# Two transformer blocks with mixed attention, routed experts and feed-forward

A Trainium2 kernel in Tile, and a series of changes to it. Each change is traced through the code, then its result is given.

The kernel holds 512 tokens as four 128-row tiles, normalises them with `normed`, transposes them on TensorE and keeps the activations that `mm3` multiplies as a high and a low F32R part, so that `mm3` forms one product from three matmuls. Most weights stream through raw tiles (`wraw`, `rx`, `rx2`) and are split into high and low tiles, mostly `whi` and `wlo`, by ScalarE and VectorE. PSUM is used as eight banks: two `mm`, two `tp`, and four in a pool that `four_banks` opens. The routed experts gather 96 rows each from `xn_d`, run gate, up and down products, and add their result into `xa_d` by an accumulating scatter; the rows of an expert beyond the first 96 go through a dynamic loop. Dependencies between tiles are tracked from their reads and writes, and the `order` calls add scheduling edges without a wait.

## The inputs

The reference program's inputs, by name, type and shape:

~~~text
x: float32 [1, 512, 1024]
ln1_g: float32 [1, 1024]
w_in: float32 [1, 1024, 5632]
w_branch_sb: float32 [1, 512, 1024]
w_branch_hg: float32 [1, 512, 1024]
hg_norm_g: float32 [1, 512]
hg_lb_logits: float32 [2, 512]
w_out: float32 [1, 1024, 1024]
ln2_g: float32 [1, 1024]
w_router_group: float32 [1, 1024, 4]
b_router_group: float32 [1, 4]
w_router_expert: float32 [1, 1024, 16]
b_router_expert: float32 [1, 16]
w_exp_gate: float32 [1, 16, 1024, 512]
w_exp_up: float32 [1, 16, 1024, 512]
w_exp_down: float32 [1, 16, 512, 1024]
final_g: float32 [1024]
mem_2: float32 [1, 256, 1024]
norm_mix_2: float32 [1, 1024]
w_in_2: float32 [1, 1024, 3584]
diff_q_gain_2: float32 [1, 64]
diff_k_gain_2: float32 [1, 64]
diff_lambda_2: float32 [1, 4, 64]
diff_subln_2: float32 [1, 128]
group_scale_2: float32 [1, 1024]
w_out_2: float32 [1, 1024, 1024]
norm_x_2: float32 [1, 1024]
norm_mem_2: float32 [1, 1024]
xq_2: float32 [1, 1024, 1024]
xkv_2: float32 [1, 1024, 2048]
xq_gain_2: float32 [1, 256]
xk_gain_2: float32 [1, 256]
xo_2: float32 [1, 1024, 1024]
norm_ffn_2: float32 [1, 1024]
w_gate_2: float32 [1, 1024, 2816]
w_up_2: float32 [1, 1024, 2816]
w_down_2: float32 [1, 2816, 1024]
~~~

## The kernel

This version passes the check below. Parts that the changes do not touch are left out, as marked.

~~~python
import math
from contextlib import ExitStack
import numpy as np
import concourse.bass as bass
import concourse.tile as tile
from concourse import mybir
F32 = mybir.dt.float32
F32R = mybir.dt.float32r
BF = mybir.dt.bfloat16
U8 = mybir.dt.uint8
I32 = mybir.dt.int32
AF = mybir.ActivationFunctionType
OP = mybir.AluOpType
AX = mybir.AxisListType.X
PSUM = bass.MemoryType.PSUM
DRAM = bass.MemoryType.DRAM
D = 1024
S = 512
NT = 4
EPS = 1e-6
NEG = -1e30
NEXP = 16
HID = 2816
CAP = 96
OVER = 10
NSL = 12
NRX = 8
# ... lines 28 to 68 left out
CONSTS, OFF = shape_constants()
def bcast_row(ap, n):
    return bass.AP(tensor=ap.tensor, offset=ap.offset, ap=[[0, 128], [1, n]])
def body(tc, a, out):
    nc = tc.nc
    V, A, T, G = nc.vector, nc.scalar, nc.tensor, nc.gpsimd
    es = ExitStack()
    def pool(name, bufs, side=None, space=None, stack=None):
        kw = {}
        if side:
            kw["side"] = side
        if space is not None:
            kw["space"] = space
        return (stack or es).enter_context(tc.tile_pool(name=name, bufs=bufs, **kw))
    def order(later, earlier):
        tc.add_manual_dep(later.ins, earlier.ins.name,
                          mybir.DependencyInfo(mybir.DependencyClass.NoSync, mybir.DependencyReason.DATA),
                          reason="order")
    cp = pool("cp", 1)
    sp = pool("sp", 2)
    wp = pool("wp", 1)
    hp = pool("hp", 1)
    ps = pool("ps", 1, space=PSUM)
    dp = pool("dp", 1, space=DRAM)
    banks = [ExitStack(), None]
    def four_banks(name, pairs=0):
        banks[0].close()
        banks[1] = (pool(name, 1, space=PSUM, stack=banks[0]), 4 - 2 * pairs, pairs)
    four_banks("at0")
    def psum(tag, name="ps"):
        if tag == "at":
            return banks[1][0].tile([128, 512], F32, name=name, tag="at", bufs=banks[1][1])
        return ps.tile([128, 512], F32, name=name, tag=tag, bufs=2)
    def psum2(tag="at2"):
        return banks[1][0].tile([128, 2, 512], F32, name=tag, tag=tag, bufs=banks[1][2])
    def new_hT():
        return (hp.tile([128, 8, S], F32R, name="hTh"), hp.tile([128, 8, S], F32R, name="hTl"))
    x_in = a["x"][0]
    st1 = ExitStack()
    jp = pool("j1", 2, side="right", stack=st1)
    ini = ExitStack()
    ip = pool("ip", 1, side="right", stack=ini)
    csm = ip.tile([128, CONSTS["c_small"].shape[1]], F32, name="csm")
    def gain_row(n):
        g = sp.tile([128, D], F32, name="gain", bufs=1)
        nc.scalar.dma_start(g, bcast_row(a[n], D))
        return g
    xin = [jp.tile([128, D], F32, name="xin", bufs=4) for _ in range(NT)]
    g1 = sp.tile([128, D], F32, name="gain", bufs=1)
    nc.sync.dma_start(xin[0], x_in[0:128, :])
    nc.sync.dma_start(g1, bcast_row(a["ln1_g"], D))
    nc.scalar.dma_start(csm[:, :128], a["c_small"][:, :128])
    raw0 = []
    for t in range(1, NT):
        nc.sync.dma_start(xin[t], x_in[t * 128:(t + 1) * 128, :])
        if t > 1:
            raw0.append(wp.tile([128, 8, 128], F32, name="wraw", tag="wraw", bufs=3))
            c0 = 2048 + (t - 2) * 128
            nc.sync.dma_start(raw0[-1], a["w_in"][0][:, c0:c0 + 128].rearrange("(k p) c -> p k c", p=128))
    nc.sync.dma_start(csm[:, 128:], a["c_small"][:, 128:])
    def cs(n):
        o, w = OFF[n]
        return csm[:, o:o + w]
    epsc = cp.tile([128, 1], F32, name="epsc")
    V.memset(epsc, EPS)
    onec = cp.tile([128, 1], F32, name="onec")
    V.memset(onec, 1.0)
    def ln_exp_tables():
        return tc.keep_in_program_order(A.preload_act_table_set("natural_log_exp_and_others"))
    ln_exp_tables()
    ident = cp.tile([128, 128], F32, name="ident")
    V.tensor_copy(ident, cs("ident"))
    CE = 1024
    def split(src, nk, ncol, raw=None, after=None, new=None, tags=(("whi", 4), ("wlo", 4))):
        if raw is not None:
            w = raw
        else:
            w = new(nk, ncol) if new else wp.tile([128, nk, ncol], F32, name="wraw", tag="wraw", bufs=3)
            nc.sync.dma_start(w, src)
        hi, lo = (wp.tile([128, nk, ncol], F32R, name=t, tag=t, bufs=n) for t, n in tags)
        i1 = A.copy(hi, w)
        i2 = V.tensor_sub(lo, w, hi.bitcast(F32))
        if after:
            order(i1, after[0])
            order(i2, after[1])
        last_split[:] = [i1, i2]
        return hi, lo
    last_split = []
    def load(w2, k0, nk, c0, ncol, after=None, new=None):
        return split(w2[k0 * 128:(k0 + nk) * 128, c0:c0 + ncol].rearrange("(k p) c -> p k c", p=128), nk, ncol,
                     after=after, new=new)
    def parts(x):
        return [q if isinstance(q, list) else [q[:, k, :] for k in range(q.shape[1])] for q in x]
    def mm3(o, lh, ll, rh, rl, first, last):
        T.matmul(o, lh, rh, start=first, stop=False)
        T.matmul(o, lh, rl, start=False, stop=False)
        T.matmul(o, ll, rh, start=False, stop=last)
    def ws(w2, nk, c0, ntile, x, n, evac, lead=0, raws=()):
        xh, xl = parts(x)
        per = CE // (nk * 128)
        got = []
        for j in range(ntile):
            if j % per == 0:
                if j // per < len(raws):
                    got = [split(None, nk, per * 128, raws[j // per])]
                else:
                    got = [load(w2, 0, nk, c0 + j * 128, min(per, ntile - j) * 128)]
            wh, wl = got[0]
            cc = slice((j % per) * 128, (j % per) * 128 + 128)
            if j < lead:
                if j == 0:
                    firsts = []
                o = psum("mm")
                firsts.append((o, wh, wl, cc))
                if j == lead - 1:
                    for hf in range(2):
                        t0, t1 = hf * n // 2, (hf + 1) * n // 2
                        for o, wh, wl, cc in firsts:
                            for k in range(nk):
                                mm3(o[:, t0:t1], wh[:, k, cc], wl[:, k, cc], xh[k][:, t0:t1], xl[k][:, t0:t1],
                                    k == 0, k == nk - 1)
                    for i, f in enumerate(firsts):
                        evac(i, f[0][:, :n])
                continue
            o = psum("mm")
            for k in range(nk):
                mm3(o[:, :n], wh[:, k, cc], wl[:, k, cc], xh[k][:, :n], xl[k][:, :n], k == 0, k == nk - 1)
            evac(j, o[:, :n])
    def ts(w2, nk, c0, ntok, x, evac, by_token=True, tag="mm", after=None, korder=None, new=None):
        xh, xl = parts(x)
        kk = CE // 512
        ks = korder or list(range(0, nk, kk))
        def part(o, w, k0, t):
            wh, wl = w
            for k in range(kk):
                mm3(o, xh[k0 + k][:, t * 128:(t + 1) * 128], xl[k0 + k][:, t * 128:(t + 1) * 128],
                    wh[:, k, :], wl[:, k, :], k0 == ks[0] and k == 0, k0 == ks[-1] and k == kk - 1)
        if by_token:
            ch = [load(w2, k0, kk, c0, 512, after, new) for k0 in ks]
            for t in range(ntok):
                o = psum(tag)
                for k0, w in zip(ks, ch):
                    part(o, w, k0, t)
                evac(t, o)
        else:
            o = [psum(tag[t] if isinstance(tag, list) else tag) for t in range(ntok)]
            for k0 in ks:
                w = load(w2, k0, kk, c0, 512, after, new)
                for t in range(ntok):
                    part(o[t], w, k0, t)
            for t in range(ntok):
                evac(t, o[t])
    def hilo(hi, lo, src):
        A.copy(hi, src)
        last_lo[:] = [V.tensor_sub(lo, src, hi.bitcast(F32))]
    last_lo = []
    def normed(xrow, g, p, pre=None):
        ss = sp.tile([128, 1], F32, name="ss", bufs=4)
        lr = sp.tile([128, 1], F32, name="lnr", bufs=4)
        q = sp.tile([128, 1], F32, name="rstd", bufs=4)
        j = p.tile([128, D], F32, name="hn", bufs=2)
        if pre is None:
            A.activation(j, xrow, AF.Square, accum_out=ss)
        else:
            A.activation(j[:, 512:], xrow[:, 512:], AF.Square, accum_out=ss)
        A.activation(lr, ss, AF.Ln, bias=epsc if pre is None else pre, scale=1.0 / D)
        A.activation(q, lr, AF.Exp, scale=-0.5)
        h = p.tile([128, D], F32, name="hn", bufs=2)
        for c in (0, 512):
            V.scalar_tensor_tensor(h[:, c:c + 512], xrow[:, c:c + 512], q, g[:, c:c + 512], op0=OP.mult, op1=OP.mult)
        return h
    def half_ss(xrow, p):
        ss = sp.tile([128, 1], F32, name="ss", bufs=4)
        j = p.tile([128, 512], F32, name="hj", bufs=1)
        A.activation(j, xrow[:, :512], AF.Square, accum_out=ss)
        pre = sp.tile([128, 1], F32, name="pre", bufs=4)
        V.tensor_scalar(pre, ss, 1.0 / D, EPS, op0=OP.mult, op1=OP.add)
        return pre
    def transposed(h, t, put, tag="tp"):
        for c0 in (0, 4):
            o = psum(tag).rearrange("p (c t) -> p c t", c=4)
            for c in range(4):
                T.transpose(o[:, c, :], h[:, (c0 + c) * 128:(c0 + c + 1) * 128], ident)
            put(c0, t, o)
    def put_hT(hT):
        def f(c0, t, o):
            hilo(hT[0][:, c0:c0 + 4, t * 128:(t + 1) * 128], hT[1][:, c0:c0 + 4, t * 128:(t + 1) * 128], o)
        return f
    def rms_bcast(m, n, p, w=S, rbufs=2, name="rb"):
        q = p.tile([128, S], F32, name=name, bufs=rbufs)[:, :w]
        A.activation(q, m, AF.Ln, bias=epsc, scale=1.0 / n)
        A.activation(q, q, AF.Exp, scale=-0.5)
        return q
    def sums(tag, ones, *sq):
        w = sq[0].shape[1]
        m = psum2()[:, 0, :w] if tag == "at2" else psum(tag)[:, :w]
        for i, q in enumerate(sq):
            T.matmul(m, ones, q, start=(i == 0), stop=(i == len(sq) - 1))
        return m
    hT = new_hT()
    for t in range(NT):
        transposed(normed(xin[t], g1, jp), t, put_hT(hT))
    ones64r = cp.tile([128, 128], F32R, name="ones64r")
    order(V.tensor_copy(ones64r, cs("ones64")), last_lo[0])
    ones64 = ones64r.bitcast(F32)
    eid = cp.tile([128, 16], F32, name="eid")
    order(V.tensor_copy(eid, cs("eid")), last_lo[0])
    spare = cp.tile([128, 1], F32, name="spare")
    order(V.tensor_copy(spare, cs("spare")), last_lo[0])
    rows = ip.tile([128, 128], F32, name="rows")
    G.memset(rows, 0.0)
    RO = {}
    r = 0
    for n, cnt in (("hg_norm_g", 4), ("hg_lb_logits", 8), ("group_scale_2", 8), ("xq_gain_2", 2),
                   ("xk_gain_2", 2), ("diff_subln_2", 1)):
        RO[n] = r
        ap = a[n]
        nc.gpsimd.dma_start(rows[r:r + cnt, :], bass.AP(tensor=ap.tensor, offset=ap.offset, ap=[[128, cnt], [1, 128]]))
        r += cnt
    for n in ("diff_q_gain_2", "diff_k_gain_2"):
        RO[n] = r
        ap = a[n]
        nc.gpsimd.dma_start(rows[r:r + 1, :], bass.AP(tensor=ap.tensor, offset=ap.offset, ap=[[0, 1], [0, 2], [1, 64]]))
        r += 1
    pr = psum("tp")
    T.transpose(pr[:, :128], rows, ident)
    cols = cp.tile([128, 128], F32, name="cols")
    order(V.tensor_copy(cols, pr[:, :128]), last_lo[0])
    def col(n, i=0):
        return cols[:, RO[n] + i:RO[n] + i + 1]
    identb = cp.tile([128, 128], BF, name="identb")
    order(V.tensor_copy(identb, ident), last_lo[0])
    negsb = cp.tile([128, 128], BF, name="negsb")
    order(V.tensor_copy(negsb, cs("neg_sb")), last_lo[0])
    negdf = cp.tile([128, 128], F32, name="negdf")
    order(V.tensor_copy(negdf, cs("neg_df")), last_lo[0])
    strictb = cp.tile([128, 128], BF, name="strictb")
    order(V.tensor_copy(strictb, cs("strict")), last_lo[0])
    slotb = cp.tile([128, 128], BF, name="slotb")
    order(V.tensor_copy(slotb, cs("slot")), last_lo[0])
    tokb = cp.tile([128, NT, 3], BF, name="tokb")
    order(V.tensor_copy(tokb, cs("tok").rearrange("p (b c) -> p b c", c=3)), last_lo[0])
    onesb = cp.tile([128, 128], BF, name="onesb")
    G.memset(onesb, 1.0)
    tri = cp.tile([128, 128], F32R, name="tri")
    order(V.tensor_copy(tri, cs("tri")), last_lo[0])
    onesr = cp.tile([128, 128], F32R, name="onesr")
# ... lines 316 to 319 left out
    lbt = cp.tile([128, 5, 4], F32, name="lbt")
# ... lines 321 to 329 left out
    lv = ip.tile([128, 4, 64], F32, name="lv")
    nc.gpsimd.dma_start(lv, bcast_row(a["diff_lambda_2"], 256).rearrange("p (i d) -> p i d", i=4))
    lp = ip.tile([128, 2, 64], F32, name="lp")
    lv2 = lv.rearrange("p (i j) d -> p i j d", j=2)
    order(V.tensor_mul(lp, lv2[:, :, 0, :], lv2[:, :, 1, :]), last_lo[0])
    ls = cp.tile([128, 2], F32, name="ls")
    V.reduce_sum(ls, lp, axis=AX)
    A.activation(ls, ls, AF.Exp)
    lam = cp.tile([128, 1], F32, name="lam")
    V.scalar_tensor_tensor(lam, ls[:, 0:1], 0.2, ls[:, 1:2], op0=OP.add, op1=OP.subtract)
    gdf = cp.tile([128, 4], F32, name="gdf")
    V.tensor_scalar(gdf, cols[:, RO["group_scale_2"] + 4:RO["group_scale_2"] + 8], col("diff_subln_2"), 1.0 - 0.2,
                    op0=OP.mult, op1=OP.mult)
    gq8 = cp.tile([128, 1], F32, name="gq8")
# ... lines 344 to 348 left out
    yhg = [yp.tile([128, 4, S], F32R, name=f"yhg{i}") for i in range(2)]
    ysb = [yp.tile([128, 4, S], F32R, name=f"ysb{i}") for i in range(2)]
    slp = pool("slp", 1, stack=at)
    mask = yp.tile([128, S], F32, name="mask")
    G.memset(mask[:, 128:], 0.0)
    V.tensor_copy(mask[:, :128], negsb)
    def slot(name):
        return slp.tile([128, S], F32, name=name, tag="sl", bufs=NSL)
    def slots2(name):
        return slp.tile([128, 2, S], F32, name=name, tag="sl2", bufs=4)
# ... lines 359 to 361 left out
    segf = hg.tile([128, S], F32, name="lf", bufs=1)
    nc.scalar.dma_start(segf, a["c_big"][:, 0:S])
    seg = hg.tile([128, S], BF, name="seg")
    V.tensor_copy(seg, segf)
    mk = hg.tile([128, 5, 8, 64], U8, name="mk")
    mf = hg.tile([128, S], F32, name="lf", bufs=1)[:, :320]
# ... lines 368 to 370 left out
    hgt = hg.tile([128, 4, S], F32, name="hgt")
    def ev_f(t, o):
        s = slot("hk")
        hk[t] = s
        A.activation(s, o, AF.Sigmoid)
        V.tensor_scalar(s, s, oml[:, t:t + 1], lb[:, t:t + 1], op0=OP.mult, op1=OP.add)
    def ev_q(t, o):
        hqq[t] = slots2("hq")
        for h in range(2):
            q = hqq[t][:, h, :]
            hq[2 * t + h] = q
            G.memset(q[64 - 64 * h:128 - 64 * h, :], 0.0)
            A.activation(q[64 * h:64 * h + 64, :], o[64 * h:64 * h + 64, :], AF.Silu)
    def ev_g(t, o):
        A.copy(hgt[:, t, :], o)
    def ev_i(t, o):
        hv[t] = slot("hv")
        A.copy(hv[t], o)
# ... lines 389 to 391 left out
    for t in range(4):
        lf = hg.tile([128, S], F32, name="lf", bufs=1)
# ... lines 394 to 401 left out
    KT = [hg.tile([128, S], F32, name=f"KT{i}") for i in range(2)]
    QT = [hg.tile([128, 2, 256], F32, name=f"QT{i}") for i in range(2)]
    ST = [hg.tile([128, 3, 128], F32, name=f"ST{i}") for i in range(2)]
    for z in KT + QT + ST:
        G.memset(z, 0.0)
    def halves(ap, m):
        return ap.rearrange("p (g h i) -> p g h i", h=2, i=m)
    def blocks(ap):
        return ap.rearrange("p (b t) -> p b t", b=4)
    turn = [0]
    def hgrn_pair(t):
        std = hg.tile([128, 2, 4, 128], F32, name="std", bufs=2)
# ... lines 414 to 421 left out
        for lev, m in enumerate((1, 2, 4, 8, 16, 32, 64)):
            i = turn[0] % 2
            turn[0] += 1
            K_, Q_ = KT[i], QT[i]
            ng = S // (2 * m)
            cv = halves(cum, m)
            e = hg.tile([128, S], F32, name="e", bufs=2)
# ... lines 429 to 458 left out
        e = hg.tile([128, S], F32, name="e", bufs=2)
# ... lines 460 to 463 left out
        dec = hg.tile([128, 2, 1], F32, name="dec", bufs=2)
        A.activation(dec, blocks(cum)[:, 1:3, 127:128], AF.Exp)
        e = hg.tile([128, S], F32, name="e", bufs=2)
        A.activation(e[:, 0:384], cum[:, 128:512], AF.Exp)
        qd = hg.tile([128, 384], F32, name="qd", bufs=1)
# ... lines 469 to 474 left out
        kt = hg.tile([128, 384], F32, name="kt", bufs=1)
# ... lines 476 to 495 left out
        sq = hg.tile([128, S], F32, name="sq", bufs=1)
        A.activation(sq, o, AF.Square)
        rb = rms_bcast(sums("at", ones64, sq), 64, hg, rbufs=1)
        y = hg.tile([128, S], F32, name="sq", bufs=1)
# ... lines 500 to 505 left out
    def ev_sq(t0):
        def f(t, o):
            sq_[t0 + t] = slot("sq")
            A.activation(sq_[t0 + t], o, AF.Copy, scale=0.125)
        return f
    def ev_sk(t0):
        def f(t, o):
            sk_[t0 + t] = slot("sk")
            last_sk[:] = [A.copy(sk_[t0 + t], o)]
        return f
    def ev_sv(t, o):
        sv_[t] = slot("sv")
        A.copy(sv_[t], o)
# ... lines 519 to 529 left out
    def sb_pair(t):
        y = psum("tp", name="ysbp")
        z, ph, pl = {}, {}, {}
        for j in (3, 2, 1, 0):
# ... lines 534 to 537 left out
            z[j] = sb.tile([128, 2, n], F32, name=f"z{j}", bufs=2 if j > 1 else 1)
            V.tensor_add(z[j], o, mask[:, None, :n].to_broadcast([128, 2, n]))
            ph[j], pl[j] = (sb.tile([128, 2, n], F32R, name=f"p{q}{j}", bufs=2 if j > 1 else 1) for q in "hl")
            e = sb.tile([128, 2, S], F32, name="ea", bufs=2)[:, :, :n]
# ... lines 542 to 564 left out
    def ev_gate(key):
        def f(t, o):
            if key == "s":
                if t % 2 == 0:
                    gtp[0] = slots2("gt")
                gt[key, t] = gtp[0][:, t % 2, :]
            else:
                gt[key, t] = slot("gt")
            order(A.copy(gt[key, t], o), last_sk[0])
        return f
# ... lines 575 to 579 left out
    knT = kvp.tile([128, 8, 256], F32, name="knT")
    xst1 = ExitStack()
    xp = pool("xp", 1, side="right", stack=xst1)
    xr = xp.tile([128, NT, D], F32, name="xr")
# ... lines 584 to 589 left out
    def sig(key, t):
        return order(A.activation(gt[key, t], gt[key, t], AF.Sigmoid), last_exp[0])
    def ev_b1(c):
        def f(t, o):
            tm[t] = gp.tile([128, S], F32, name="tm", bufs=3)
            V.tensor_mul(tm[t], o, gt["s", c + t])
        return f
    def ev_b2(c):
        def f(t, o):
            q = gt["h", c + t]
            V.tensor_mul(q, o, q)
            V.tensor_add(tm[t], tm[t], q)
            hilo(mg[0][:, c + t, :], mg[1][:, c + t, :], tm[t])
        return f
# ... lines 604 to 611 left out
    at.close()
    def residual_product(w2, xT, p, then, tag="at", korder=None):
        pre = {}
        def ev0(t, o):
            V.tensor_add(xr[:, t, :512], xr[:, t, :512], o)
            pre[t] = half_ss(xr[:, t, :], p)
        def ev1(t, o):
            V.tensor_add(xr[:, t, 512:], xr[:, t, 512:], o)
            then(t, pre[t])
        ts(w2, 8, 0, 4, xT, ev0, by_token=False, tag=tag, korder=korder)
        ts(w2, 8, 512, 4, xT, ev1)
    est = ExitStack()
    mtp = pool("mtp", 1, stack=est)
    mT = (mtp.tile([128, 8, 256], F32R, name="mTh"), mtp.tile([128, 8, 256], F32R, name="mTl"))
# ... lines 626 to 628 left out
    for t in range(2):
        q = mn.tile([128, D], F32, name="min", bufs=2)
        nc.scalar.dma_start(q, a["mem_2"][0][t * 128:(t + 1) * 128, :])
        transposed(normed(q, gm_, mn), t, put_hT(mT))
    mnst.close()
    rk = pool("rk", 1, stack=est)
    rxp = pool("rxp", 1, stack=est)
    nx_ = [0]
    def raw_x(nk, ncol):
        i = nx_[0] % (NRX + NRX2 + 3)
        nx_[0] += 1
        if i < NRX:
            return rxp.tile([128, nk, ncol], F32, name="rx", tag="rx", bufs=NRX)
        if i >= NRX + NRX2:
            return wp.tile([128, nk, ncol], F32, name="wraw", tag="wraw", bufs=3)
        return ep.tile([128, nk, ncol], F32, name="rx2", tag="rx2", bufs=NRX2)
    rst = ExitStack()
    rp = pool("rp", 1, side="right", stack=rst)
    g2 = gain_row("ln2_g")
    xn_d = dp.tile([S + 128, D], F32, name="xn_d")
    xa_d = dp.tile([S + 128, D], F32, name="xa_d")
    zz = rp.tile([128, D], F32, name="hn", bufs=2)
    G.memset(zz, 0.0)
    nc.gpsimd.dma_start(xn_d[S:, :], zz)
    nc.gpsimd.dma_start(xa_d[S:, :], zz)
    wr = rp.tile([128, 8, 20], F32, name="wr")
    nc.scalar.dma_start(wr[:, :, 0:4], a["w_router_group"][0].rearrange("(k p) c -> p k c", p=128))
    nc.scalar.dma_start(wr[:, :, 4:20], a["w_router_expert"][0].rearrange("(k p) c -> p k c", p=128))
    br = rp.tile([20, 1], F32, name="br")
    nc.scalar.dma_start(br[0:4, :], a["b_router_group"].rearrange("o c -> c o"))
    nc.scalar.dma_start(br[4:20, :], a["b_router_expert"].rearrange("o c -> c o"))
    L = rk.tile([128, NT, 20], F32, name="L")
    def route_block(t, pre):
        nc.gpsimd.dma_start(xa_d[t * 128:(t + 1) * 128, :], xr[:, t, :])
        h = normed(xr[:, t, :], g2, rp, pre)
        nc.gpsimd.dma_start(xn_d[t * 128:(t + 1) * 128, :], h)
        tT = rp.tile([128, 8, 128], F32, name="tT", bufs=2)
        def put(c0, t_, o):
            A.copy(tT[:, c0:c0 + 4, :], o)
        transposed(h, t, put)
        pl_ = psum("at")
        for k in range(8):
            T.matmul(pl_[:20, :128], wr[:, k, :], tT[:, k, :], start=(k == 0), stop=(k == 7))
        lgT = rp.tile([20, 128], F32, name="lgT", bufs=2)
        V.tensor_scalar(lgT, pl_[:20, :128], br, None, op0=OP.add)
        pq = psum("at")
        T.transpose(pq[:, :20], lgT, ident[:20, :20])
        V.tensor_copy(L[:, t, :], pq[:, :20])
    residual_product(a["w_out"][0], mg, rp, route_block)
    nt_ = [0]
    def rt(shape):
        nt_[0] += 1
        return rk.tile([128] + shape, F32, name=f"rt{nt_[0]}")
    def place(v):
        c = rt([NT, 4, 4])
        V.tensor_tensor(c, v[:, :, None, :].to_broadcast([128, NT, 4, 4]),
                        v[:, :, :, None].to_broadcast([128, NT, 4, 4]), op=OP.is_gt)
        for j in range(1, 4):
            V.tensor_tensor(c[:, :, j, :j], v[:, :, :j], v[:, :, j:j + 1].to_broadcast([128, NT, j]), op=OP.is_ge)
        r = rt([NT, 4])
        V.reduce_sum(r, c, axis=AX)
        return r
# ... lines 691 to 693 left out
    em = rt([NT, 4, 4])
    V.tensor_mul(em, el.rearrange("p b (g j) -> p b g j", g=4), og[:, :, :, None].to_broadcast([128, NT, 4, 4]))
    ing = rt([NT, 4])
    V.reduce_sum(ing, em.rearrange("p b g j -> p b j g"), axis=AX)
    pl = place(ing)
    def of_group(q, o_):
        V.tensor_mul(q.rearrange("p b (g j) -> p b g j", g=4), og[:, :, :, None].to_broadcast([128, NT, 4, 4]),
                     o_[:, :, None, :].to_broadcast([128, NT, 4, 4]))
    both = rt([NT, 4])
    V.tensor_scalar(both, pl, 1.5, None, op0=OP.is_lt)
    oab = rk.tile([128, NT, 16], BF, name="oab")
# ... lines 705 to 744 left out
    tw = rk.tile([128, NT, 16, 6], BF, name="tw")
# ... lines 746 to 751 left out
    idx = rk.tile([CAP, NEXP], I32, name="idx")
    wsl = rk.tile([CAP, NEXP], F32, name="wsl")
    def slots_of(pi, n, ix, w):
        pis = rk.tile([CAP, n, 6], F32, name="pis", bufs=2)
        V.tensor_copy(pis, pi)
        q = rk.tile([CAP, n], F32, name="piq", bufs=2)
        V.tensor_scalar(q, pis[:, :, 2], -1.0, 1.0, op0=OP.mult, op1=OP.add)
        V.scalar_tensor_tensor(q, q, spare[:CAP, :], pis[:, :, 0], op0=OP.mult, op1=OP.add)
        V.scalar_tensor_tensor(ix, pis[:, :, 1], 128.0, q, op0=OP.mult, op1=OP.add)
        V.tensor_add(q, pis[:, :, 3], pis[:, :, 4])
        V.tensor_add(w, q, pis[:, :, 5])
    def find_slots(e0, ne=4):
        pi = psum("tp")[:CAP, :6 * ne].rearrange("p (e c) -> p e c", c=6)
        for e in range(ne):
            for b in range(NT):
                eq = rk.tile([128, CAP], BF, name="eqs", bufs=8)
                V.tensor_scalar(eq, slotb[:, :CAP], mrank[:, b, e0 + e:e0 + e + 1], None, op0=OP.is_equal)
                T.matmul(pi[:, e, :], eq, tw[:, b, e0 + e, :], start=(b == 0), stop=(b == NT - 1))
        slots_of(pi, ne, idx[:, e0:e0 + ne], wsl[:, e0:e0 + ne])
# ... lines 771 to 778 left out
    tmp = rt([16])
    V.tensor_scalar(nov, cnt, float(CAP), None, op0=OP.is_gt)
    for lim in range(2 * CAP, S, CAP):
        V.tensor_scalar(tmp, cnt, float(lim), None, op0=OP.is_gt)
        V.tensor_add(nov, nov, tmp)
    ovi = rt([16])
    V.tensor_tensor_scan(ovi, onesf[:, :16], nov, 0.0, op0=OP.mult, op1=OP.add)
    ovb = rt([16])
    V.tensor_sub(ovb, ovi, nov)
    nov_i = rk.tile([128, 1], I32, name="nov_i")
# ... lines 789 to 792 left out
    def ev_k(t, o):
        A.copy(knT[:, t, :], o)
        q = rk.tile([128, 256], F32, name="ksq", bufs=3)
        A.activation(q, o, AF.Square)
        kraw[t] = q
        if t % 2:
            rb = rk.tile([128, 256], F32, name="krb", bufs=2)
            A.activation(rb, sums("tp", onesf, kraw[t - 1], q), AF.Ln, bias=epsc, scale=1.0 / 256)
            A.activation(rb, rb, AF.Exp, scale=-0.5)
            for i in range(2):
                kn = knT[:, t - 1 + i, :]
                V.scalar_tensor_tensor(kn, kn, col("xk_gain_2", i), rb, op0=OP.mult, op1=OP.mult)
    def ev_v(c0):
        def f(t, o):
            A.copy(mv[:, t, c0:c0 + 512], o)
        return f
    ws(a["xkv_2"][0], 8, 0, 8, mT, 256, ev_k)
    ep_st = ExitStack()
    ep = pool("ep", 1, side="right", stack=ep_st)
    XG = hp.tile([128, 4, D], F32, name="XG", tag="hTh")
    XT = hp.tile([128, 4, 8, CAP], F32R, name="XT", tag="hTl")
    def fetch(ix, i):
        G.indirect_dma_start(out=XG[:CAP, i, :], out_offset=None, in_=xn_d[:, :],
                             in_offset=bass.IndirectOffsetOnAxis(ap=ix, axis=0))
    def prep(j, i):
        xg = XG[:CAP, j, :]
        for c0 in (0, 4):
            o = psum("at")[:, :4 * CAP].rearrange("p (c t) -> p c t", c=4)
            for c in range(4):
                T.transpose(o[:, c, :], xg[:, (c0 + c) * 128:(c0 + c + 1) * 128], ident[:CAP, :CAP])
            hilo(XT[:, 2 * i, c0:c0 + 4, :], XT[:, 2 * i + 1, c0:c0 + 4, :], o)
    def expert(wsrc, ix, wcol, i, then=None):
        yo = XG[:CAP, 2 + i, :]
        xh, xl = XT[:, 2 * i], XT[:, 2 * i + 1]
        step("turn")
        gu = []
        for wn in ("w_exp_gate", "w_exp_up"):
            o = psum("mm")[:CAP, :]
            for k0 in range(0, 8, 2):
                wh, wl = wsrc(wn, k0, 2)
                for k in range(2):
                    mm3(o, xh[:, k0 + k, :], xl[:, k0 + k, :], wh[:, k, :], wl[:, k, :], k0 + k == 0, k0 + k == 7)
            gu.append(o)
            if not gu[1:]:
                if then:
                    then()
                step("down")
        act = ep.tile([CAP, 512], F32, name="act", bufs=1)
        last_silu[:] = [A.activation(act, gu[0], AF.Silu)]
        V.tensor_mul(act, act, gu[1])
        ah = ep.tile([128, 4, CAP], F32R, name="ah", bufs=1)
        al = ep.tile([128, 4, CAP], F32R, name="al", bufs=1)
        def turn():
            o = psum("tp")[:, :4 * CAP].rearrange("p (c t) -> p c t", c=4)
            for c in range(4):
                T.transpose(o[:, c, :], act[:, c * 128:(c + 1) * 128], ident[:CAP, :CAP])
            hilo(ah, al, o)
        def down():
            oo = [psum("at")[:CAP, :] for _ in range(2)]
            for k in range(4):
                wh, wl = wsrc("w_exp_down", k, 1)
                for c in range(2):
                    mm3(oo[c], ah[:, k, :], al[:, k, :], wh[:, 0, c * 512:(c + 1) * 512],
                        wl[:, 0, c * 512:(c + 1) * 512], k == 0, k == 3)
            for c in range(2):
                A.activation(yo[:, c * 512:(c + 1) * 512], oo[c], AF.Copy, scale=wcol)
            G.indirect_dma_start(out=xa_d[:, :], out_offset=bass.IndirectOffsetOnAxis(ap=ix, axis=0),
                                 in_=yo, in_offset=None, compute_op=OP.add)
        pending.update(turn=turn, down=down)
    def step(n):
        f = pending.pop(n, None)
        if f:
            f()
    def finish():
        step("turn")
        step("down")
    pending = {}
    last_silu = []
    def static_w(e):
        def f(wn, k0, n):
            if (e, wn, k0) in ready:
                return ready.pop((e, wn, k0))
            return split(None, n, 1024 // n, ahead.pop((e, wn, k0), None) or raw_w(e, wn, k0, n))
        return f
    def raw_w(e, wn, k0, n):
        w = raw_x(n, 1024 // n)
        nc.sync.dma_start(w, a[wn][0, e, k0 * 128:(k0 + n) * 128, :].rearrange("(k p) c -> p k c", p=128))
        return w
    ahead, ready = {}, {}
    def load_ahead(e):
        seq = [(e, wn, k0, 2) for wn in ("w_exp_gate", "w_exp_up") for k0 in range(0, 8, 2)]
        seq += [(e + 1, "w_exp_gate", k0, 2) for k0 in range(0, 8, 2)]
        seq += [(e, "w_exp_down", k0, 1) for k0 in range(4)]
        for e_, wn, k0, n in seq[:NRX + NRX2]:
            ahead[e_, wn, k0] = raw_w(e_, wn, k0, n)
        for e_, wn, k0, n in seq[:3]:
            ready[e_, wn, k0] = split(None, n, 1024 // n, ahead.pop((e_, wn, k0)))
    def further_blocks():
        with tc.If(nb > 0):
            it = rk.tile([128, 1], F32, name="it")
            V.memset(it, 0.0)
            with tc.For_i(0, nb, 1):
                sel = rk.tile([128, 16], F32, name="sel")
                s2 = rk.tile([128, 16], F32, name="s2")
# ... lines 897 to 899 left out
                q3 = rk.tile([128, 3], F32, name="q3")
# ... lines 901 to 904 left out
                V.tensor_sub(q3[:, 1:2], it, q3[:, 1:2])
                V.tensor_scalar(q3[:, 1:2], q3[:, 1:2], float(CAP), float(CAP), op0=OP.mult, op1=OP.add)
                ms = rk.tile([128, NT, 16], F32, name="ms")
                V.tensor_mul(ms, mrank, sel[:, None, :].to_broadcast([128, NT, 16]))
                mb = rk.tile([128, NT], F32, name="mb")
                V.reduce_sum(mb, ms, axis=AX)
                V.tensor_scalar(mb, mb, q3[:, 1:2], None, op0=OP.subtract)
                two = rk.tile([128, NT, 6], F32, name="two")
                for c in range(6):
                    V.tensor_mul(ms, tw[:, :, :, c], sel[:, None, :].to_broadcast([128, NT, 16]))
                    V.reduce_sum(two[:, :, c], ms, axis=AX)
                twb = rk.tile([128, NT, 6], BF, name="twb")
                V.tensor_copy(twb, two)
                pi = psum("tp")[:CAP, :6]
                for b in range(NT):
                    eq = rk.tile([128, CAP], BF, name="eqs", bufs=8)
                    V.tensor_scalar(eq, slotb[:, :CAP], mb[:, b:b + 1], None, op0=OP.is_equal)
                    T.matmul(pi, eq, twb[:, b, :], start=(b == 0), stop=(b == NT - 1))
                ixo = rk.tile([CAP, 1], I32, name="ixo")
                wso = rk.tile([CAP, 1], F32, name="wso")
                slots_of(pi.rearrange("p (o c) -> p o c", o=1), 1, ixo, wso)
                ei = rk.tile([128, 1], I32, name="ei")
                V.tensor_copy(ei, q3[:, 0:1])
                er = nc.values_load(ei[0:1, 0:1], min_val=0, max_val=NEXP - 1)
                def dyn_w(wn, k0, n):
                    return split(a[wn][0, bass.ds(er, 1), k0 * 128:(k0 + n) * 128, :].rearrange(
                        "o (k p) c -> p (o k) c", p=128), n, 1024 // n, tags=(("wraw", 3), ("wraw", 3)))
                fetch(ixo, 0)
                prep(0, 1)
                expert(dyn_w, ixo, wso, 1)
# ... lines 935 to 945 left out
        def then(e=e):
            if e + 1 < NEXP:
                prep((e + 1) % 2, (e + 1) % 2)
            if e + 2 < NEXP:
                fetch(idx[:, e + 2:e + 3], e % 2)
# ... lines 951 to 954 left out
    ep_st.close()
    order(ln_exp_tables(), last_silu[0])
    mvp = pool("mvp", 1, side="right", stack=kvst)
    mv = mvp.tile([128, 2, D], F32, name="mv")
    aft = list(last_split)
    for c0 in (0, 512):
        ts(a["xkv_2"][0], 8, 1024 + c0, 2, mT, ev_v(c0), by_token=False, tag="tp" if c0 else "mm", after=aft,
           new=lambda nk, ncol: rxp.tile([128, nk, ncol], F32, name="rx", tag="rx", bufs=NRX))
# ... lines 963 to 965 left out
    gn = cb.tile([128, D], F32, name="gain2", bufs=1)
    nc.scalar.dma_start(gn, bcast_row(a["norm_mix_2"], D))
    x2_d = dp.tile([S, D], F32, name="x2_d")
    hT = new_hT()
    for t in range(NT):
        xv = cb.tile([128, D], F32, name="xv", bufs=4)
# ... lines 972 to 980 left out
    def slot2(name, dt=F32):
        return mp.tile([128, S], dt, name=name, tag="s2", bufs=15)
    tst = ExitStack()
    tb = pool("tb", 1, side="right", stack=tst)
    def tmp_(name, bufs):
        return tb.tile([128, S], F32, name=name, tag=name, bufs=bufs)
    four_banks("at1", 2)
    def pair_(name, bufs):
        return tb.tile([128, 2, S], F32, name=name, tag=name, bufs=bufs)
    w2 = a["w_in_2"][0]
    dqn, dkn, dvn = {}, {}, {}
    def sq_sums(tag, ones, o, name):
        q = tmp_(name, 1)
        A.activation(q, o, AF.Square)
        hl = [tb.tile([128, S], F32R, name=name + n, bufs=2 if name == "sq" else 1) for n in "hl"]
        hilo(*hl, q)
        return sums(tag, ones, *hl)
    def qk_norm(o):
        raw = tmp_("raw", 4)
        V.tensor_copy(raw, o)
        return raw, rms_bcast(sq_sums("tp", ones64r, o, "sq"), 64, tb)
    def ev_dq(c):
        def f(t, o):
            raw, rb = qk_norm(o)
            dqn[c + t] = slot2("dq")
            V.scalar_tensor_tensor(dqn[c + t], raw, gq8, rb, op0=OP.mult, op1=OP.mult)
        return f
    def ev_dk(c):
        def f(t, o):
            raw, rb = qk_norm(o)
            dkn[c + t] = slot2("dk")
            V.scalar_tensor_tensor(dkn[c + t], raw, col("diff_k_gain_2"), rb, op0=OP.mult, op1=OP.mult)
        return f
    def ev_dv(t, o):
        dvn[t] = slot2("dv")
        A.copy(dvn[t], o)
    def diff_head(h):
        oT = psum("tp")
        for i in range(4):
# ... lines 1020 to 1025 left out
            st = sp.tile([128, 2, 3], F32, name="dmx", bufs=4)
# ... lines 1027 to 1045 left out
        for i in range(2):
            mx[i][4 + h] = mp.tile([128, S], F32R, name="mxd", tag="mxd", bufs=8)
# ... lines 1048 to 1054 left out
    tabs = tb.tile([128, 3, S], F32, name="tabs")
# ... lines 1056 to 1059 left out
    def ev_rv(t, o):
        rv[t] = slot2("rv")
        A.copy(rv[t], o)
    def ev_rg(t, o):
        rg[t] = slot2("rg")
        A.copy(rg[t], o)
    def rotated(o, scale):
        raw = tmp_("raw", 4)
        A.activation(raw, o, AF.Copy, scale=scale)
        sw = tmp_("sw", 2)
        for g in range(4):
            src = g ^ 1
            nc.scalar.dma_start(sw[g * 32:(g + 1) * 32, :], raw[src * 32:(src + 1) * 32, :])
        V.tensor_mul(raw, raw, ct)
        V.tensor_mul(sw, sw, st_)
        return raw, sw
    def ev_rq(c):
        def f(t, o):
            raw, sw = rotated(o, 1.0)
            rq[c + t] = slot2("rq")
            V.tensor_add(rq[c + t], raw, sw)
        return f
    def ev_rk(c):
        def f(t, o):
            raw, sw = rotated(o, 0.125)
            rk_[c + t] = slot2("rk")
            V.tensor_add(rk_[c + t], raw, sw)
        return f
# ... lines 1088 to 1125 left out
    xr = xp.tile([128, NT, D], F32, name="xr2")
    for t in range(NT):
        nc.gpsimd.dma_start(xr[:, t, :], x2_d[t * 128:(t + 1) * 128, :])
    def normed_product(w, xT, gname, korder=None):
        g = gain_row(gname)
        st = ExitStack()
        p = pool("nx", 1, side="right", stack=st)
        hT_ = new_hT()
        def then(t, pre):
            transposed(normed(xr[:, t, :], g, p, pre), t, put_hT(hT_))
        residual_product(w, xT, p, then, ["mm", "mm", "tp", "tp"], korder)
        st.close()
        return hT_
# ... lines 1139 to 1142 left out
    oT = (xa.tile([128, 8, S], F32R, name="xoh"), xa.tile([128, 8, S], F32R, name="xol"))
    qn = {}
    vh, vl = (xa.tile([128, 2, D], F32R, name=n) for n in ("vh", "vl"))
    def xtile(name, bufs, dt=F32):
        return xa.tile([128, S], dt, name=name, bufs=bufs)
# ... lines 1148 to 1161 left out
    def x_head(h):
        pts = [psum("at") for _ in range(2)]
        for i2 in range(2):
# ... lines 1165 to 1169 left out
            mx_ = sp.tile([128, 2], F32, name="xmx", bufs=3)
            V.reduce_max(mx_, o, axis=AX)
            V.tensor_scalar(mx_, mx_, -1.0 / 16, None, op0=OP.mult)
            sm = sp.tile([128, 2], F32, name="xsm", bufs=3)
            p = xa.tile([128, 2, 256], F32, name="xp_", bufs=2)
# ... lines 1175 to 1200 left out
    NH = HID // 128
    aT = (fp.tile([128, NH, S], F32R, name="aTh"), fp.tile([128, NH, S], F32R, name="aTl"))
    sg = {}
    def ev_fg(t, o):
        sg[t] = fp.tile([128, S], F32, name="fsg", bufs=1)
        A.activation(sg[t], o, AF.Silu)
    def ev_fu(c):
        def f(t, o):
            V.tensor_mul(sg[t], sg[t], o)
            hilo(aT[0][:, c + t, :], aT[1][:, c + t, :], sg[t])
        return f
    for c in range(0, NH):
# ... lines 1213 to 1215 left out
        elif c > 1:
            ws(a["w_gate_2"][0], 8, c * 128, 1, hT, S, ev_fg)
            ws(a["w_up_2"][0], 8, c * 128, 1, hT, S, ev_fu(c))
    def ev_out(c0):
        def f(t, o):
            V.tensor_add(xr[:, t, c0:c0 + 512], xr[:, t, c0:c0 + 512], o)
            nc.scalar.dma_start(out[0, t * 128:(t + 1) * 128, c0:c0 + 512], xr[:, t, c0:c0 + 512])
        return f
# ... lines 1224 to 1230 left out
_CONST_NAMES = list(CONSTS)
def build(inputs):
# ... lines 1233 to 1235 left out
    for name, arr in list(inputs.items()) + list(CONSTS.items()):
        arr = np.ascontiguousarray(arr)
        arrays[f"in_{name}_dram"] = arr
        args[name] = nc.dram_tensor(f"in_{name}_dram", arr.shape, mybir.dt.from_np(arr.dtype),
                                    kind="ExternalInput").ap()
    out = nc.dram_tensor("out_0_dram", (1, S, D), F32, kind="ExternalOutput").ap()
# ... lines 1242 to 1244 left out
def kernel(**inputs):
    from concourse.bass_utils import run_bass_kernel_spmd
    nc, arrays = build(inputs)
    r = run_bass_kernel_spmd(nc, [arrays], core_ids=[0])
    return r.results[0]["out_0_dram"]
~~~

## The check

Each version is built for the chip and then run in the instruction-level simulator with its race detector on. The run must end, and the outputs must be finite and agree with the reference within bounds. A version can fail by a data race (a PSUM bank conflict among them), a semaphore race, a deadlock, NaN or inf, wrong values, a read of memory that it has not written, or a refusal by the build. The simulator fills memory that was never written with NaN and refuses most reads of bytes that still belong to an earlier tile. Tile gives a tile its slot at its first write; tiles of one tag take their slots in the order in which the code first writes them, while other ready work may be reordered; a deadlock over slots is found when the kernel is built.

## Change 1, to the kernel above

~~~diff
--- before.py
+++ after.py
@@ -114,9 +114,9 @@
         nc.scalar.dma_start(g, bcast_row(a[n], D))
         return g
     xin = [jp.tile([128, D], F32, name="xin", bufs=4) for _ in range(NT)]
-    g1 = sp.tile([128, D], F32, name="gain", bufs=1)
+    g1r = ip.tile([1, D], F32, name="g1r")
     nc.sync.dma_start(xin[0], x_in[0:128, :])
-    nc.sync.dma_start(g1, bcast_row(a["ln1_g"], D))
+    nc.scalar.dma_start(g1r, a["ln1_g"])
     nc.scalar.dma_start(csm[:, :128], a["c_small"][:, :128])
     raw0 = []
     for t in range(1, NT):
@@ -125,7 +125,6 @@
             raw0.append(wp.tile([128, 8, 128], F32, name="wraw", tag="wraw", bufs=3))
             c0 = 2048 + (t - 2) * 128
             nc.sync.dma_start(raw0[-1], a["w_in"][0][:, c0:c0 + 128].rearrange("(k p) c -> p k c", p=128))
-    nc.sync.dma_start(csm[:, 128:], a["c_small"][:, 128:])
     def cs(n):
         o, w = OFF[n]
         return csm[:, o:o + w]
@@ -170,7 +169,7 @@
         for j in range(ntile):
             if j % per == 0:
                 if j // per < len(raws):
-                    got = [split(None, nk, per * 128, raws[j // per])]
+                    got = [raws[j // per]]
                 else:
                     got = [load(w2, 0, nk, c0 + j * 128, min(per, ntile - j) * 128)]
             wh, wl = got[0]
@@ -244,11 +243,13 @@
         pre = sp.tile([128, 1], F32, name="pre", bufs=4)
         V.tensor_scalar(pre, ss, 1.0 / D, EPS, op0=OP.mult, op1=OP.add)
         return pre
-    def transposed(h, t, put, tag="tp"):
+    def transposed(h, t, put, tag="tp", seen=None):
         for c0 in (0, 4):
             o = psum(tag).rearrange("p (c t) -> p c t", c=4)
             for c in range(4):
-                T.transpose(o[:, c, :], h[:, (c0 + c) * 128:(c0 + c + 1) * 128], ident)
+                i = T.transpose(o[:, c, :], h[:, (c0 + c) * 128:(c0 + c + 1) * 128], ident)
+            if seen is not None:
+                seen[:] = [i]
             put(c0, t, o)
     def put_hT(hT):
         def f(c0, t, o):
@@ -266,8 +267,30 @@
             T.matmul(m, ones, q, start=(i == 0), stop=(i == len(sq) - 1))
         return m
     hT = new_hT()
+    wz = ip.tile([128, S], BF, name="wz")
+    V.memset(wz, 0.0)
+    wo = psum("mm")
+    one = ip.tile([1, 128], F32, name="one")
+    V.memset(one, 1.0)
+    g1 = psum2().rearrange("p i c -> p (i c)")
+    for i in range(2):
+        T.matmul(g1[:, i * 512:(i + 1) * 512], one, g1r[:, i * 512:(i + 1) * 512], start=True, stop=True)
+    last_t = []
+    def keep_busy(n):
+        for _ in range(n):
+            i = T.matmul(wo, wz[:, :128], wz, start=True, stop=True)
+            if last_t:
+                order(i, last_t[0])
+    keep_busy(14)
+    early = []
     for t in range(NT):
-        transposed(normed(xin[t], g1, jp), t, put_hT(hT))
+        transposed(normed(xin[t], g1, jp), t, put_hT(hT), seen=last_t)
+        if t < 2:
+            keep_busy((7, 0)[t])
+        if t == 1:
+            early = [split(None, 8, 128, raw) for raw in raw0]
+    raw0 = early
+    nc.scalar.dma_start(csm[:, 128:], a["c_small"][:, 128:])
     ones64r = cp.tile([128, 128], F32R, name="ones64r")
     order(V.tensor_copy(ones64r, cs("ones64")), last_lo[0])
     ones64 = ones64r.bitcast(F32)
~~~

The change loads `ln1_g` as one row, broadcasts it by matmul into a `psum2()` tile used as `g1`, adds `keep_busy` matmuls, splits `raw0` early, and loads `csm[:, 128:]` once, later, on the scalar queue. Two things are to be checked: whether every read of `csm[:, 128:]` follows its only load, and whether the pool that `four_banks("at0")` opens has a slot for tag `at2`.

`nc.scalar.dma_start(csm[:, 128:], a["c_small"][:, 128:])` is traced after the four `transposed` calls. The printed `cs` calls behind it, from `cs("ones64")` to `cs("tri")`, come after their write. In front of it stands one `cs` call, `cs("ident")`, which fills a 128-column tile, while `csm[:, :128]` keeps its own early load. This place does not stop the version.

`four_banks("at0")` leaves `pairs` at 0, so `banks[1]` holds the pool, 4 - 2 * 0 = 4, and 0. `psum2()` asks for `bufs=banks[1][2]`, so tag `at2` has 0 slots; the four others belong to tag `at`. The slot is needed at the first write of `g1`, the `T.matmul(g1[:, i * 512:(i + 1) * 512], ...)` with i = 0. A slot comes from a free one or from the release of an earlier holder. Here the count is zero and there is no earlier `at2` tile, so this matmul waits for ever. `normed(xin[0], g1, jp)` reads `g1`, `transposed` reads its `h`, and `hT` is filled from that, so all of them stand behind it. The build finds the deadlock.

Verdict: it deadlocks.

Result: the version deadlocked.

~~~text
DeadlockException: Deadlock detected!
Tile at2_111 (needed by I-112, InstMatmult from kernel.py::277) is waiting for a slot of tag 'at2' (without tag= or offset=, a tile's tag is its name) of pool 'at0'.
Tile gain_3368 (needed by I-3369, InstDMACopy from kernel.py::114) is waiting for a slot of tag 'gain' (without tag= or offset=, a tile's tag is its name) of pool 'sp' (bufs=1); all of that tag's slots are held by gain_3304.
Tile whi_501 (needed by I-503, InstTensorCopy from kernel.py::148) is waiting for a slot of tag 'whi' (without tag= or offset=, a tile's tag is its name) of pool 'wp' (bufs=4); all of that tag's slots are held by whi_183, whi_187, whi_433, whi_467.
[cut]
~~~

## Change 2, to the kernel above

~~~diff
--- before.py
+++ after.py
@@ -222,7 +222,7 @@
         A.copy(hi, src)
         last_lo[:] = [V.tensor_sub(lo, src, hi.bitcast(F32))]
     last_lo = []
-    def normed(xrow, g, p, pre=None):
+    def normed(xrow, g, p, pre=None, by_four=False):
         ss = sp.tile([128, 1], F32, name="ss", bufs=4)
         lr = sp.tile([128, 1], F32, name="lnr", bufs=4)
         q = sp.tile([128, 1], F32, name="rstd", bufs=4)
@@ -235,7 +235,11 @@
         A.activation(q, lr, AF.Exp, scale=-0.5)
         h = p.tile([128, D], F32, name="hn", bufs=2)
         for c in (0, 512):
-            V.scalar_tensor_tensor(h[:, c:c + 512], xrow[:, c:c + 512], q, g[:, c:c + 512], op0=OP.mult, op1=OP.mult)
+            ho, xi, gi = (z[:, c:c + 512] for z in (h, xrow, g))
+            if by_four:
+                ho = ho.rearrange("q (k p) -> q p k", k=4)
+                xi, gi = (z.rearrange("q (p k) -> q p k", k=4) for z in (xi, gi))
+            V.scalar_tensor_tensor(ho, xi, q, gi, op0=OP.mult, op1=OP.mult)
         return h
     def half_ss(xrow, p):
         ss = sp.tile([128, 1], F32, name="ss", bufs=4)
@@ -652,15 +656,17 @@
     nc.gpsimd.dma_start(xn_d[S:, :], zz)
     nc.gpsimd.dma_start(xa_d[S:, :], zz)
     wr = rp.tile([128, 8, 20], F32, name="wr")
-    nc.scalar.dma_start(wr[:, :, 0:4], a["w_router_group"][0].rearrange("(k p) c -> p k c", p=128))
-    nc.scalar.dma_start(wr[:, :, 4:20], a["w_router_expert"][0].rearrange("(k p) c -> p k c", p=128))
+    for hf in range(2):
+        for n, c0, c1 in (("w_router_group", 0, 4), ("w_router_expert", 4, 20)):
+            nc.scalar.dma_start(wr[:, 4 * hf:4 * hf + 4, c0:c1],
+                                a[n][0][512 * hf:512 * hf + 512, :].rearrange("(p k) c -> p k c", k=4))
     br = rp.tile([20, 1], F32, name="br")
     nc.scalar.dma_start(br[0:4, :], a["b_router_group"].rearrange("o c -> c o"))
     nc.scalar.dma_start(br[4:20, :], a["b_router_expert"].rearrange("o c -> c o"))
     L = rk.tile([128, NT, 20], F32, name="L")
     def route_block(t, pre):
         nc.gpsimd.dma_start(xa_d[t * 128:(t + 1) * 128, :], xr[:, t, :])
-        h = normed(xr[:, t, :], g2, rp, pre)
+        h = normed(xr[:, t, :], g2, rp, pre, by_four=True)
         nc.gpsimd.dma_start(xn_d[t * 128:(t + 1) * 128, :], h)
         tT = rp.tile([128, 8, 128], F32, name="tT", bufs=2)
         def put(c0, t_, o):
@@ -810,7 +816,9 @@
     ep_st = ExitStack()
     ep = pool("ep", 1, side="right", stack=ep_st)
     XG = hp.tile([128, 4, D], F32, name="XG", tag="hTh")
-    XT = hp.tile([128, 4, 8, CAP], F32R, name="XT", tag="hTl")
+    XT = hp.tile([128, 4, 8, 128], F32R, name="XT", tag="hTl")
+    A.activation(XT[:, :, :, CAP:].rearrange("p a b c -> p (a b) c"),
+                 spare[:, :, None].to_broadcast([128, 32, 128 - CAP]), AF.Copy, scale=0.0)
     def fetch(ix, i):
         G.indirect_dma_start(out=XG[:CAP, i, :], out_offset=None, in_=xn_d[:, :],
                              in_offset=bass.IndirectOffsetOnAxis(ap=ix, axis=0))
@@ -820,19 +828,19 @@
             o = psum("at")[:, :4 * CAP].rearrange("p (c t) -> p c t", c=4)
             for c in range(4):
                 T.transpose(o[:, c, :], xg[:, (c0 + c) * 128:(c0 + c + 1) * 128], ident[:CAP, :CAP])
-            hilo(XT[:, 2 * i, c0:c0 + 4, :], XT[:, 2 * i + 1, c0:c0 + 4, :], o)
+            hilo(XT[:, 2 * i, c0:c0 + 4, :CAP], XT[:, 2 * i + 1, c0:c0 + 4, :CAP], o)
     def expert(wsrc, ix, wcol, i, then=None):
         yo = XG[:CAP, 2 + i, :]
         xh, xl = XT[:, 2 * i], XT[:, 2 * i + 1]
         step("turn")
         gu = []
         for wn in ("w_exp_gate", "w_exp_up"):
-            o = psum("mm")[:CAP, :]
+            o = psum("mm")
             for k0 in range(0, 8, 2):
                 wh, wl = wsrc(wn, k0, 2)
                 for k in range(2):
                     mm3(o, xh[:, k0 + k, :], xl[:, k0 + k, :], wh[:, k, :], wl[:, k, :], k0 + k == 0, k0 + k == 7)
-            gu.append(o)
+            gu.append(o[:CAP, :])
             if not gu[1:]:
                 if then:
                     then()
@@ -876,7 +884,7 @@
         return f
     def raw_w(e, wn, k0, n):
         w = raw_x(n, 1024 // n)
-        nc.sync.dma_start(w, a[wn][0, e, k0 * 128:(k0 + n) * 128, :].rearrange("(k p) c -> p k c", p=128))
+        nc.sync.dma_start(w, a[wn][0, e, k0 * 128:(k0 + n) * 128, :].rearrange("(p k) c -> p k c", k=n))
         return w
     ahead, ready = {}, {}
     def load_ahead(e):
@@ -927,8 +935,13 @@
                 V.tensor_copy(ei, q3[:, 0:1])
                 er = nc.values_load(ei[0:1, 0:1], min_val=0, max_val=NEXP - 1)
                 def dyn_w(wn, k0, n):
-                    return split(a[wn][0, bass.ds(er, 1), k0 * 128:(k0 + n) * 128, :].rearrange(
-                        "o (k p) c -> p (o k) c", p=128), n, 1024 // n, tags=(("wraw", 3), ("wraw", 3)))
+                    if n == 2:
+                        src = a[wn][0, bass.ds(er, 1), k0 // 4 * 512:k0 // 4 * 512 + 512, :].rearrange(
+                            "o (p k) c -> p (o k) c", k=4)[:, k0 % 4:k0 % 4 + 2, :]
+                    else:
+                        src = a[wn][0, bass.ds(er, 1), k0 * 128:(k0 + n) * 128, :].rearrange(
+                            "o (k p) c -> p (o k) c", p=128)
+                    return split(src, n, 1024 // n, tags=(("wraw", 3), ("wraw", 3)))
                 fetch(ixo, 0)
                 prep(0, 1)
                 expert(dyn_w, ixo, wso, 1)
~~~

The change reorders features by four in `normed` and `wr`, changes the row order of the gate and up weights in `raw_w` and `dyn_w`, and pads `XT` to 128 columns. Two things are to be checked: whether `raw_w` and `dyn_w` each give every k-chunk the rows whose features that chunk of `XT` holds, and whether the padding columns of `XT` are written before `mm3` reads them.

With `by_four=True`, `ho` is viewed as `"q (k p) -> q p k"` and `xi` as `"q (p k) -> q p k"`, so column c + 128k + p of `h` receives feature c + 4p + k. Through `xn_d`, `fetch` and `prep`, chunk m of `XT` holds feature 512 * (m // 4) + 4p + m % 4 on partition p. `dyn_w` with `n == 2` reads 512 rows by fours and takes planes k0 % 4 and the next, which are those rows. `raw_w` views only 256 rows with `"(p k) c -> p k c", k=n`, so for n = 2 its chunk k holds row 128 * k0 + 2p + k. At k0 = 0, k = 0, partition 1 meets feature 4 with weight row 2, and partition 127 meets feature 508 with row 254.

The padding is sound: the `A.activation` into `XT[:, :, :, CAP:]` writes 4 * 8 * 32 zeros per partition and is traced before `prep` and before the `mm3` calls, which wait for it as readers.

`static_w` takes every gate and up tile from `raw_w`, directly or through `load_ahead`. `mm3` therefore sums features times foreign rows: finite numbers, but wrong ones, which `down` scatters into `xa_d`.

Verdict: it gives wrong values.

Result: the version gave wrong values.

~~~text
output 0 (1, 512, 1024): relative error 1.101e+00 (under 2e-2 is asked for); farthest at (0, 434, 193): -353.0592041015625 for 458.3798522949219
~~~

## Change 3, to the kernel above

~~~diff
--- before.py
+++ after.py
@@ -114,9 +114,9 @@
         nc.scalar.dma_start(g, bcast_row(a[n], D))
         return g
     xin = [jp.tile([128, D], F32, name="xin", bufs=4) for _ in range(NT)]
-    g1 = sp.tile([128, D], F32, name="gain", bufs=1)
+    g1r = ip.tile([1, D], F32, name="g1r")
     nc.sync.dma_start(xin[0], x_in[0:128, :])
-    nc.sync.dma_start(g1, bcast_row(a["ln1_g"], D))
+    nc.scalar.dma_start(g1r, a["ln1_g"])
     nc.scalar.dma_start(csm[:, :128], a["c_small"][:, :128])
     raw0 = []
     for t in range(1, NT):
@@ -170,7 +170,7 @@
         for j in range(ntile):
             if j % per == 0:
                 if j // per < len(raws):
-                    got = [split(None, nk, per * 128, raws[j // per])]
+                    got = [raws[j // per]]
                 else:
                     got = [load(w2, 0, nk, c0 + j * 128, min(per, ntile - j) * 128)]
             wh, wl = got[0]
@@ -235,7 +235,8 @@
         A.activation(q, lr, AF.Exp, scale=-0.5)
         h = p.tile([128, D], F32, name="hn", bufs=2)
         for c in (0, 512):
-            V.scalar_tensor_tensor(h[:, c:c + 512], xrow[:, c:c + 512], q, g[:, c:c + 512], op0=OP.mult, op1=OP.mult)
+            V.scalar_tensor_tensor(h[:, c:c + 512], xrow[:, c:c + 512], q, g[c // 512] if isinstance(g, list) else g[:, c:c + 512],
+                                     op0=OP.mult, op1=OP.mult)
         return h
     def half_ss(xrow, p):
         ss = sp.tile([128, 1], F32, name="ss", bufs=4)
@@ -244,11 +245,13 @@
         pre = sp.tile([128, 1], F32, name="pre", bufs=4)
         V.tensor_scalar(pre, ss, 1.0 / D, EPS, op0=OP.mult, op1=OP.add)
         return pre
-    def transposed(h, t, put, tag="tp"):
+    def transposed(h, t, put, tag="tp", seen=None):
         for c0 in (0, 4):
             o = psum(tag).rearrange("p (c t) -> p c t", c=4)
             for c in range(4):
-                T.transpose(o[:, c, :], h[:, (c0 + c) * 128:(c0 + c + 1) * 128], ident)
+                i = T.transpose(o[:, c, :], h[:, (c0 + c) * 128:(c0 + c + 1) * 128], ident)
+            if seen is not None:
+                seen[:] = [i]
             put(c0, t, o)
     def put_hT(hT):
         def f(c0, t, o):
@@ -266,8 +269,30 @@
             T.matmul(m, ones, q, start=(i == 0), stop=(i == len(sq) - 1))
         return m
     hT = new_hT()
+    wz = ip.tile([128, S], BF, name="wz")
+    V.memset(wz, 0.0)
+    wo = psum("mm")
+    one = ip.tile([1, 128], F32, name="one")
+    V.memset(one, 1.0)
+    g1 = [psum("at") for _ in range(2)]
+    for i in range(2):
+        T.matmul(g1[i], one, g1r[:, i * 512:(i + 1) * 512], start=True, stop=True)
+    last_t = []
+    def keep_busy(n):
+        for _ in range(n):
+            i = T.matmul(wo, wz[:, :128], wz, start=True, stop=True)
+            if last_t:
+                order(i, last_t[0])
+    keep_busy(14)
+    early = []
     for t in range(NT):
-        transposed(normed(xin[t], g1, jp), t, put_hT(hT))
+        transposed(normed(xin[t], g1, jp), t, put_hT(hT), seen=last_t)
+        if t < 2:
+            keep_busy((7, 0)[t])
+        if t == 1:
+            early = [split(None, 8, 128, raw) for raw in raw0]
+    raw0 = early
+    nc.scalar.dma_start(csm[:, 128:], a["c_small"][:, 128:])
     ones64r = cp.tile([128, 128], F32R, name="ones64r")
     order(V.tensor_copy(ones64r, cs("ones64")), last_lo[0])
     ones64 = ones64r.bitcast(F32)
~~~

The change broadcasts a one-row `ln1_g` by matmul into two `psum("at")` tiles used as `g1`, adds `keep_busy` matmuls, splits `raw0` early, and issues a second load of `csm[:, 128:]` on the scalar queue. Two things are to be checked: whether both loads of `csm[:, 128:]` are ordered with its readers, and whether `wo`, `g1` and the early `whi`/`wlo` tiles get and free their slots.

The sync-queue load of `csm[:, 128:]` is traced first, the scalar-queue load after the four `transposed` calls. Both bring the same columns of `c_small`. Queue order would not separate them: "DMA: Bandwidth & Descriptors" in the Trainium skill gives only the completion semaphore as an order. The tracked write-after-write dependency on `csm` supplies that wait. `cs("ident")` has its load in front of it, and `cs("ones64")`, `cs("eid")` and the rest follow the second load and wait for it as readers.

`wo` takes one of two `mm` slots. Its 14 + 7 + 0 matmuls are its only accessors; the 14 get no `order` edge, since `last_t` is still empty, and the edges of the 7 point back to a transpose already traced, so it is released. `four_banks("at0")` gives tag `at` 4 - 2 * 0 = 4 slots; `g1` takes two until the last `normed` of the loop, while `transposed` uses `tp`. In these `normed` calls each `V.scalar_tensor_tensor` has one PSUM tensor, `g[c // 512]`. The early splits read two of three `wraw` tiles and take two of four `whi` and `wlo` slots. `hT` needs none of those, and `ws` unpacks each pair by `wh, wl = got[0]`.

Verdict: it passes the check.

Result: the version passed the check.

## Change 4, on top of change 3

~~~diff
--- before.py
+++ after.py
@@ -125,7 +125,6 @@
             raw0.append(wp.tile([128, 8, 128], F32, name="wraw", tag="wraw", bufs=3))
             c0 = 2048 + (t - 2) * 128
             nc.sync.dma_start(raw0[-1], a["w_in"][0][:, c0:c0 + 128].rearrange("(k p) c -> p k c", p=128))
-    nc.sync.dma_start(csm[:, 128:], a["c_small"][:, 128:])
     def cs(n):
         o, w = OFF[n]
         return csm[:, o:o + w]
~~~

The change removes the sync-queue load of `csm[:, 128:]`, leaving the scalar-queue load issued after the four `transposed` calls as the only one. Two things are to be checked: whether everything read from `csm` before that remaining load, `cs("ident")` included, lies in `csm[:, :128]`, and whether every later `cs` reader, such as the copies into `ones64r` and `eid`, waits for that load.

Up to the remaining load, the code traced from the first `csm` load reads `xin`, `g1r`, `one`, `wz`, `epsc`, `raw0`, `ident` and tiles made from them. The single `cs` call there is `V.tensor_copy(ident, cs("ident"))`. `ident` is [128, 128], so the slice is 128 columns wide, the width of the piece that `nc.scalar.dma_start(csm[:, :128], a["c_small"][:, :128])` fetches on its own ahead of the rest. That load is traced before the copy, and the copy waits for it. The offset of `ident` in `OFF` is not printed, but a separate early load of exactly that width points to `ident` standing first in `c_small`; with that, nothing in front of the later load touches `csm[:, 128:]`.

The printed `cs` calls behind the remaining load fill `ones64r`, `eid`, `spare`, `negsb`, `negdf`, `strictb`, `slotb`, `tokb` and `tri`. Each reads columns that this load writes, so each has a read-after-write dependency and waits for its completion. The `order(..., last_lo[0])` edges only add a scheduling order and remove no wait. The load needs no result of those copies: ScalarE issues it among activations that read `xin` and `epsc`, and of the `cs` constants `hT` needs only `ident`. The copies get written bytes and no circle arises.

Verdict: it passes the check.

Result: the version passed the check.
